# A change to a kernel

A Trainium2 kernel in Tile. Each change is traced through the code before it is run; then its result is given, and at the end why.

## The inputs

From the reference program:

~~~python
D_MODEL = 1024
BATCH = 1
SEQ = 512
DEPTH = 1
N_META = 16
D_FF = 2816
D_CONV = 512
CONV_WIDTH = 31
D_SSM = 512
SSM_GROUP = 16
N_SSM_GROUPS = D_SSM // SSM_GROUP
SSM_STATE = 64
N_BRANCHES = 2
D_IN = 2 * D_CONV + D_SSM + N_BRANCHES * D_MODEL
DT_MIN = 1e-3
DT_MAX = 1e-1
EPS = 1e-6
kernel_name = "hybrid_meta_conformer_conv_s5_gated_macaron"
~~~

The reference program's inputs, by name, type and shape:

~~~text
x: float32 [1, 512, 1024]
meta_tokens: float32 [16, 1024]
ffn1_norm: float32 [1, 1024]
ffn1_w1: float32 [1, 1024, 2816]
ffn1_w3: float32 [1, 1024, 2816]
ffn1_w2: float32 [1, 2816, 1024]
mix_norm: float32 [1, 1024]
w_in: float32 [1, 1024, 3584]
b_gate: float32 [1, 2048]
conv_dw: float32 [1, 31, 512]
conv_dw_b: float32 [1, 512]
conv_ln_g: float32 [1, 512]
conv_ln_b: float32 [1, 512]
conv_proj: float32 [1, 512, 1024]
ssm_lam_re: float32 [1, 32, 64]
ssm_lam_im: float32 [1, 32, 64]
ssm_log_dt: float32 [1, 32]
ssm_b_re: float32 [1, 32, 64, 16]
ssm_b_im: float32 [1, 32, 64, 16]
ssm_c_re: float32 [1, 32, 16, 64]
ssm_c_im: float32 [1, 32, 16, 64]
ssm_d: float32 [1, 512]
ssm_w_v: float32 [1, 512, 1024]
ssm_w_g: float32 [1, 512, 1024]
w_out: float32 [1, 1024, 1024]
ffn2_norm: float32 [1, 1024]
ffn2_w1: float32 [1, 1024, 2816]
ffn2_w3: float32 [1, 1024, 2816]
ffn2_w2: float32 [1, 2816, 1024]
final_norm: float32 [1024]
~~~

## The kernel

This version passes the check below. Parts that the changes do not touch are left out, as marked.

~~~python
import math
from contextlib import ExitStack
import concourse.bass as bass
import concourse.tile as tile
from concourse import mybir
from concourse.masks import make_identity
from concourse._compat import with_exitstack
F32 = mybir.dt.float32
F32R = mybir.dt.float32r
I32 = mybir.dt.int32
AF = mybir.ActivationFunctionType
ALU = mybir.AluOpType
P = 128
NMETA = 16
S = 512
L = S + NMETA
D = 1024
KD = D // P
FF = 2816
CHUNKS = (8, 8, 6)
DC = 512
KC = DC // P
CW = 31
G = 32
H = 16
T = 8
C = L // T
CM = NMETA // T
CX = C - CM
HALF = L // 2
EPS = 1e-6
MAGIC = float(1.5 * 2 ** 23)
# ... lines 33 to 39 left out
):
# ... lines 41 to 44 left out
     w_v, w_g, w_out, ffn2_norm, ffn2_w1, ffn2_w3, ffn2_w2) = (
# ... lines 46 to 49 left out
    V, A, PL = nc.vector, nc.scalar, nc.gpsimd
    cst = ctx.enter_context(tc.tile_pool(name="cst", bufs=1))
    hp = ctx.enter_context(tc.tile_pool(name="hp", bufs=9))
    op = ctx.enter_context(tc.tile_pool(name="op", bufs=1))
    rawp = ctx.enter_context(tc.tile_pool(name="rawp", bufs=4))
    wsp = ctx.enter_context(tc.tile_pool(name="wsp", bufs=8))
    tp = ctx.enter_context(tc.tile_pool(name="tp", bufs=2))
    rp = ctx.enter_context(tc.tile_pool(name="rp", bufs=2))
    psp = ctx.enter_context(tc.tile_pool(name="psp", bufs=6, space=bass.MemoryType.PSUM))
    psm = ctx.enter_context(tc.tile_pool(name="psm", bufs=2, space=bass.MemoryType.PSUM))
    seq = [0]
    def nm(s):
        seq[0] += 1
        return f"{s}_{seq[0]}"
    def one():
        return psp.tile([P, 512], F32, tag="pp", name=nm("pp"))
    def two():
        return [one()[:, :HALF], one()[:, :HALF]]
    def bank():
        return psm.tile([P, 512], F32, tag="pm", name=nm("pm"))
    def tmp():
        return tp.tile([P, L], F32, tag="t", name=nm("t"), bufs=4)
    def tmp2(tag="m", bufs=2):
        return tp.tile([P, L], F32, tag=tag, name=nm(tag), bufs=bufs)
    ident = cst.tile([P, P], F32, name="ident")
    make_identity(nc, ident)
    ones = cst.tile([P, P], F32, name="ones")
    V.memset(ones, 1.0)
    mhalf = cst.tile([P, 1], F32, name="mhalf")
    V.memset(mhalf, -0.5)
    def cols(ap, n, name):
        t = cst.tile([P, n], F32, name=name)
        A.dma_start(t, ap.rearrange("(k p) -> p k", p=P))
        return t
    h = [hp.tile([P, T, C], F32, tag="h", name=f"h{k}") for k in range(KD)]
    hv = [t.rearrange("p t c -> p (t c)") for t in h]
    xh = [op.tile([P, L], F32R, tag=f"xh{k}", name=f"xh{k}") for k in range(KD)]
    xl = [op.tile([P, L], F32R, tag=f"xl{k}", name=f"xl{k}") for k in range(KD)]
    def nat(ap):
        return ap.rearrange("p (c t) -> p t c", t=T)
    def halves(n):
        return [slice(j * HALF, (j + 1) * HALF) for j in range(2)] if n == L else [slice(0, n)]
    def split(hi, lo, src):
        A.copy(hi, src)
        V.tensor_tensor(lo, src, hi.bitcast(F32), op=ALU.subtract)
    def load_w(ap, nk, ncol=P):
        raw = rawp.tile([P, 8 * P], F32, tag="raw", name=nm("raw"))
        n = nk * ncol
        nc.sync.dma_start(raw[:, :n].rearrange("p (k c) -> p k c", k=nk),
                          ap.rearrange("(k p) c -> p k c", p=P))
        hi = wsp.tile([P, 8 * P], F32R, tag="w", name=nm("whi"))
        lo = wsp.tile([P, 8 * P], F32R, tag="w", name=nm("wlo"))
        split(hi[:, :n], lo[:, :n], raw[:, :n])
        return (hi[:, :n].rearrange("p (k c) -> p k c", k=nk),
                lo[:, :n].rearrange("p (k c) -> p k c", k=nk))
    def mm3(outs, w, mov, nk, off=0):
        wh, wl = w
        for k in range(nk):
            for j, (a, lo) in enumerate(((wh, 0), (wl, 0), (wh, 1))):
                for n, o in enumerate(outs):
                    nc.tensor.matmul(o, a[:, k, off:off + P], mov(k, n, lo),
                                     start=(k == 0 and j == 0), stop=(k == nk - 1 and j == 2))
    def operand(k, src, gcol, n):
        dh, dl = xh[k][:, :n], xl[k][:, :n]
        A.activation(dh, src, AF.Copy, scale=gcol)
        V.scalar_tensor_tensor(dl, src, gcol, dh.bitcast(F32), op0=ALU.mult, op1=ALU.subtract)
    class SumSq:
        def __init__(self, n):
            self.n, self.acc = n, None
        def add(self, src):
            n = self.n
            sq = tmp2("sqa", 1) if self.acc is None else tmp2("sq")
            A.activation(sq[:, :n], src, AF.Square)
            if self.acc is None:
                self.acc = sq
            else:
                PL.tensor_tensor(self.acc[:, :n], self.acc[:, :n], sq[:, :n], op=ALU.add)
        def rstd(self, n_mean):
            n = self.n
            nb = -(-n // P)
            ps = bank()
            rc = cst.tile([P, 2, 8], F32, tag="rc", name=nm("rc"), bufs=2)
            if n % P:
                V.memset(rc[:, 0, nb - 1:nb], 1.0)
            for b in range(nb):
                w = min(P, n - b * P)
                nc.tensor.matmul(ps[:w, b:b + 1], self.acc[:, b * P:b * P + w], ones[:, 0:1],
                                 start=True, stop=True)
                if b == n // P - 1:
                    V.tensor_scalar(rc[:, 0, :b + 1], ps[:, :b + 1], 1.0 / n_mean, EPS,
                                    op0=ALU.mult, op1=ALU.add)
                elif w < P:
                    V.tensor_scalar(rc[:w, 0, b:b + 1], ps[:w, b:b + 1], 1.0 / n_mean, EPS,
                                    op0=ALU.mult, op1=ALU.add)
            PL.tensor_tensor(rc[:, 1, :nb], rc[:, 0, :nb], mhalf.to_broadcast([P, nb]), op=ALU.pow)
            r = rp.tile([P, L], F32, tag="r", name=nm("r"))
            for b in range(nb):
                w = min(P, n - b * P)
                if b % 4 == 0:
                    ps = bank()
                nc.tensor.matmul(ps[:, (b % 4) * P:(b % 4) * P + w],
                                 rc[:w, 1, b:b + 1].to_broadcast([w, P]), ident[:w, :w],
                                 start=True, stop=True)
                if b % 4 == 3 or b == nb - 1:
                    lo = b // 4 * 512
                    m = b * P + w - lo
                    V.tensor_copy(r[:, lo:lo + m], ps[:, :m])
            return r
    def mov528(k, n, lo):
        return (xl if lo else xh)[k][:, n * HALF:(n + 1) * HALF]
    def mov512(k, n, lo):
        return (xl if lo else xh)[k][:, :S]
    def movx(k, n, lo):
        return (xl if lo else xh)[k].rearrange("p (t c) -> p t c", t=T)[:, :, CM:]
    def ffn_up(w1, w3, f, r, n, hidden, pre=None):
        cs = slice(f * P, (f + 1) * P)
        mov = mov528 if n == L else mov512
        t1, t2 = tmp()[:, :n], tmp()[:, :n]
        for t, w, i in ((t1, w1, 0), (t2, w3, 1)):
            wt = pre[i] if pre else load_w(w[:, cs], KD)
            ps = two() if n == L else [one()]
            mm3(ps, wt, mov, KD)
            for p, sl in zip(ps, halves(n)):
                V.tensor_tensor(t[:, sl], p, r[:, sl], op=ALU.mult)
            if i == 0:
                A.activation(t1, t1, AF.Silu)
        V.tensor_tensor(t2, t2, t1, op=ALU.mult)
        split(hidden[0], hidden[1], t2)
    class Strassen:
        def __init__(self, st, n2, b):
            self.n2, self.b = n2, b
            self.sring = st.enter_context(tc.tile_pool(name=nm("sring"), bufs=4))
            self.pring = st.enter_context(tc.tile_pool(name=nm("pring"), bufs=1))
        def operands(self, kk, src, gain, r):
            n2 = self.n2
            n = 2 * n2
            n0, n1 = slice(0, n2), slice(n2, n)
            xs = []
            for k in (kk, kk + KC):
                t = tmp2()[:, :n]
                V.scalar_tensor_tensor(t, src[k], gain[:, k:k + 1], r[:, :n],
                                       op0=ALU.mult, op1=ALU.mult)
                xs.append(t)
            xa, xb = xs
            ta, tb = tmp2("sq")[:, :n], tmp2("sq")[:, :n]
            t1, t2, t3, t4 = ta[:, n0], ta[:, n1], tb[:, n0], tb[:, n1]
            PL.tensor_tensor(t1, xa[:, n1], xa[:, n0], op=ALU.subtract)
            PL.tensor_tensor(t2, xb[:, n1], t1, op=ALU.subtract)
            PL.tensor_tensor(t3, xb[:, n1], xa[:, n1], op=ALU.subtract)
            PL.tensor_tensor(t4, xb[:, n0], t2, op=ALU.subtract)
            for name, t in (("11", xa[:, n0]), ("t2", t2), ("t1", t1), ("t3", t3),
                            ("21", xb[:, n0]), ("t4", t4), ("22", xb[:, n1])):
                split(self.b[name](kk, 0), self.b[name](kk, 1), t)
        def up(self, w1, w3, f, hid2):
            n2 = self.n2
            cs = slice(f * P, (f + 2) * P)
            n0, n1 = slice(0, n2), slice(n2, 2 * n2)
            act = None
            for w in (w1, w3):
                raw = []
                for k in range(2):
                    t = rawp.tile([P, 8 * P], F32, tag="raw", name=nm("raw"))
                    t = t.rearrange("p (k c) -> p k c", k=KC)
                    nc.sync.dma_start(t, w[k * DC:(k + 1) * DC, cs].rearrange(
                        "(k p) c -> p k c", p=P))
                    raw.append(t)
                a11, a21 = raw[0][:, :, :P], raw[0][:, :, P:]
                a12, a22 = raw[1][:, :, :P], raw[1][:, :, P:]
                s1, s2, s3, s4 = (self.sring.tile([P, KC, P], F32, tag="s", name=nm("s"))
                                  for _ in range(4))
                PL.tensor_tensor(s1, a21, a22, op=ALU.add)
                PL.tensor_tensor(s2, s1, a11, op=ALU.subtract)
                PL.tensor_tensor(s3, a11, a21, op=ALU.subtract)
                PL.tensor_tensor(s4, a12, s2, op=ALU.subtract)
                def product(a, name):
                    t = wsp.tile([P, 8 * P], F32R, tag="w", name=nm("wp"))
                    t = t.rearrange("p (j k c) -> p j k c", j=2, k=KC)
                    split(t[:, 0], t[:, 1], a)
                    ps = one()[:, :n2]
                    for k in range(KC):
                        for j, (c, lo) in enumerate(((0, 0), (1, 0), (0, 1))):
                            nc.tensor.matmul(ps, t[:, c, k, :], self.b[name](k, lo),
                                             start=(k == 0 and j == 0), stop=(k == KC - 1 and j == 2))
                    return ps
                c0, c1 = tmp()[:, :2 * n2], tmp()[:, :2 * n2]
                p1, p5, u2, u3 = (self.pring.tile([P, n2], F32, tag=t, name=nm(t))
                                  for t in ("p1", "p5", "u2", "u3"))
                c00, c01, c10, c11 = c0[:, n0], c0[:, n1], c1[:, n0], c1[:, n1]
                A.copy(p1, product(a11, "11"))
                A.copy(p5, product(s1, "t1"))
                V.tensor_tensor(c00, product(a12, "21"), p1, op=ALU.add)
                V.tensor_tensor(u2, product(s2, "t2"), p1, op=ALU.add)
                V.tensor_tensor(u3, product(s3, "t3"), u2, op=ALU.add)
                PL.tensor_tensor(c11, p5, u3, op=ALU.add)
                PL.tensor_tensor(p5, p5, u2, op=ALU.add)
                V.tensor_tensor(c10, product(a22, "t4"), u3, op=ALU.add)
                V.tensor_tensor(c01, product(s4, "22"), p5, op=ALU.add)
                if act is None:
                    A.activation(c1, c1, AF.Silu)
                    A.activation(c0, c0, AF.Silu)
                    act = c0, c1
                else:
                    for j, c in ((1, c1), (0, c0)):
                        V.tensor_tensor(c, c, act[j], op=ALU.mult)
                        split(hid2[j][0], hid2[j][1], c)
    GH = G * H
# ... lines 256 to 262 left out
    ucol = cst.tile([P, 2, G], F32, name="ucol")
    r8 = cst.tile([P, G], F32, name="r8")
    def prepare_ssm(prep):
        sm = {}
        def small(name):
            if name not in sm:
                sm[name] = prep.tile([P, G], F32, tag="s_" + name, name="s_" + name)
            return sm[name]
        def big(tag, name):
            return prep.tile([P, GH], F32, tag=tag, name=name)
        def g3d(t):
            return t.rearrange("p (g h) -> p g h", g=G)
# ... lines 275 to 278 left out
        nat = prep.tile([G, 3, P], F32, name="nat")
# ... lines 280 to 283 left out
        ldt = prep.tile([G, 1], F32, name="ldt")
# ... lines 285 to 287 left out
        ps = bank()
# ... lines 289 to 291 left out
        for j, t in enumerate((lr, li, ld)):
            V.tensor_copy(t, ps[:, j * G:(j + 1) * G])
        def ts(o, i, a, op0, b=None, op1=None):
            if op1 is None:
                V.tensor_scalar(o, i, a, None, op0=op0)
            else:
                V.tensor_scalar(o, i, a, b, op0=op0, op1=op1)
        def tt(o, a, b, op):
            V.tensor_tensor(o, a, b, op=op)
        def stt(o, a, s, b, op0, op1):
            V.scalar_tensor_tensor(o, a, s, b, op0=op0, op1=op1)
        mul, add, sub = ALU.mult, ALU.add, ALU.subtract
        nn, rr, pw = small("nn"), small("rr"), small("pw")
        ii = prep.tile([P, G], I32, name="ii")
        def exp_parts(y, em):
            ts(y, y, -87.0, ALU.max, 88.0, ALU.min)
            ts(nn, y, 1.4426950408889634, mul, MAGIC, add)
            ts(nn, nn, MAGIC, sub)
            stt(rr, nn, -0.693359375, y, mul, add)
            stt(rr, nn, 2.12194440e-4, rr, mul, add)
            cf = [1.0 / math.factorial(k) for k in range(8, 0, -1)]
            ts(em, rr, cf[0], mul)
            for c in cf[1:]:
                stt(em, em, c, rr, add, mul)
            ts(ii, nn, 127.0, add, float(2 ** 23), mul)
            V.tensor_copy(pw, ii.bitcast(F32))
# ... lines 318 to 371 left out
        def cmul(o_r, o_i, a_r, a_i, b_r, b_i):
            tt(o_r, a_r, b_r, mul)
            tt(q, a_i, b_i, mul)
            tt(o_i, a_r, b_i, mul)
            tt(den, a_i, b_r, mul)
            tt(o_r, o_r, q, sub)
            tt(o_i, o_i, den, add)
# ... lines 379 to 388 left out
        def bc(t):
            return t.unsqueeze(2).to_broadcast([P, G, H])
# ... lines 391 to 397 left out
        t1, t2 = big("b3", "bt1"), big("b4", "bt2")
        p1, p2 = big("b5", "p1"), big("b6", "p2")
        def lin(o, s1, m1, s2, m2, op, t, eng=PL, g=slice(0, G)):
            o = (o if len(o.shape) == 3 else g3d(o))[:, g]
            eng.tensor_tensor(g3d(t)[:, g], bc(s2)[:, g], g3d(m2)[:, g], op=mul)
            eng.tensor_tensor(o, bc(s1)[:, g], g3d(m1)[:, g], op=mul)
            eng.tensor_tensor(o, o, g3d(t)[:, g], op=op)
        lin(p1, fr, pb1, fi, pb2, add, t1)
        lin(p2, fr, pb2, fi, pb1, sub, t2)
        xm = prep.tile([P, G, T, H], F32, tag="q16", name="xm")
# ... lines 408 to 412 left out
        n1, n2 = (t.rearrange("p (j q) -> p j q", j=4) for t in (cn1, cn2))
# ... lines 414 to 423 left out
        V.tensor_scalar(q1, pc1, sg, None, op0=mul)
# ... lines 425 to 430 left out
        for j in range(2):
            t = prep.tile([P, 3, P + H], F32, name=f"iq{j}")
# ... lines 433 to 455 left out
        cm_ = prep.tile([P, G, T, H], F32, tag="q16", name="cmat")
        ct = [(t1, PL), (big("b5", "ct3"), V), (t2, PL)]
        for j in range(2):
            g = slice(j * G // 2, (j + 1) * G // 2)
            for l in range(T):
                t, eng = ct[l % 3]
                lin(cm_[:, :, l, :], pr[l + 1], q1, pi[l + 1], q2, add, t, eng, g)
            nc.sync.dma_start(cd[:, j * 2048:(j + 1) * 2048], cm_[:, g].rearrange("p g l h -> p (g l h)"))
    with ExitStack() as st:
        hid = st.enter_context(tc.tile_pool(name="hid1", bufs=9))
        pst = st.enter_context(ExitStack())
        prep = pst.enter_context(tc.tile_pool(name="prep", bufs=1))
        g1 = cols(ffn1_norm, KD, "g1")
        mt = rawp.tile([P, 8 * P], F32, tag="raw", name="mt")[:NMETA, :]
        A.dma_start(mt, meta_tokens)
        warm = cst.tile([P, 1], F32, name="warm")
        A.activation(warm, mhalf, AF.Silu)
        xta = prep.tile([P, 4, D], F32, tag="q16", name="xta")
        up = []
# ... lines 475 to 492 left out
        g3 = cols(ffn2_norm, KD, "g3")
        bg = cols(b_gate, 2 * KD, "bg")
        dwb = cols(conv_dw_b, KC, "dwb")
        lng = cols(conv_ln_g, KC, "lng")
        lnb = cols(conv_ln_b, KC, "lnb")
        dwn = prep.tile([CW, DC], F32, name="dwn")
        A.dma_start(dwn, conv_dw)
        dwt = cst.tile([P, KC, CW], F32, name="dwt")
        ps = bank()
# ... lines 502 to 508 left out
        f0 = 0
        ssn = SumSq(L)
        for ci, nf in enumerate(CHUNKS):
            hh, hl = [], []
            for f in range(f0, f0 + nf):
                hh.append(hid.tile([P, L], F32R, tag="hh", name=nm("hh")))
                hl.append(hid.tile([P, L], F32R, tag="hl", name=nm("hl")))
                if ci == 0:
                    ffn_up(ffn1_w1, ffn1_w3, f, r, L, (hh[-1], hl[-1]), up if f == 0 else None)
                    if f == 3:
                        prepare_ssm(prep)
                elif f % 2:
                    fast.up(ffn1_w1, ffn1_w3, f - 1, list(zip(hh, hl))[-2:])
            if ci == 0:
                pst.close()
                sop = st.enter_context(tc.tile_pool(name="sop", bufs=1))
                sums = {t: [sop.tile([P, KC, HALF], F32R, name=f"q{t}{c}") for c in "hl"]
                        for t in ("t4", "t1", "t2", "t3")}
                b = {t: lambda kk, c, o=o: o[c][:, kk, :] for t, o in sums.items()}
                for t, k0, n in (("11", 0, 0), ("21", KC, 0), ("22", KC, 1)):
                    b[t] = lambda kk, c, k0=k0, n=n: mov528(k0 + kk, n, c)
                fast = Strassen(st, HALF, b)
            last = ci == len(CHUNKS) - 1
            for k in range(KD):
                if ci == 0 and k < KC:
                    fast.operands(k, hv, g1, r)
                w = load_w(ffn1_w2[f0 * P:(f0 + nf) * P, k * P:(k + 1) * P], nf)
                ps = two()
                mm3(ps, w,
                    lambda q, n, lo: (hl if lo else hh)[q][:, n * HALF:(n + 1) * HALF], nf)
                for p, sl in zip(ps, halves(L)):
                    V.scalar_tensor_tensor(hv[k][:, sl], p, 0.5, hv[k][:, sl],
                                           op0=ALU.mult, op1=ALU.add)
                if last:
                    operand(k, hv[k], g2[:, k:k + 1], L)
                    ssn.add(hv[k])
            f0 += nf
        r = ssn.rstd(D)
    with ExitStack() as st:
        mx = st.enter_context(tc.tile_pool(name="mx", bufs=1))
        sp = st.enter_context(tc.tile_pool(name="sp", bufs=2))
        rx = r.rearrange("p (t c) -> p t c", t=T)[:, :, CM:]
        def win(col):
            return load_w(w_in[:, col * P:(col + 1) * P], KD)
        def t8(ap):
            return ap.rearrange("p (t c) -> p t c", t=T)
        def proj(col):
            w = win(col)
            ps = two()
            mm3(ps, w, mov528, KD)
            return ps
        def scaled(dst, ps):
            for p, sl in zip(ps, halves(L)):
                V.tensor_tensor(dst[:, sl], p, r[:, sl], op=ALU.mult)
        sa, sz, ub = {}, {}, {}
        et = []
        def ssm_tables(i):
            e = mx.tile([P, 2, 8, C], F32, tag=f"e{i}", name=f"e{i}")
            cur = sp.tile([P, 2, 8], F32, tag="cur", name=nm("cur"))
# ... lines 568 to 572 left out
            while m < C:
# ... lines 574 to 576 left out
                def cb(j):
                    return cur[:, j, :].unsqueeze(2).to_broadcast([P, 8, n])
# ... lines 579 to 585 left out
                if m < C:
                    w3 = sp.tile([P, 16], F32, tag="tw3", name=nm("tw3"), bufs=1).rearrange("p (a g) -> p a g", a=2)
# ... lines 588 to 593 left out
        def ssm_in(i):
            ps = proj(8 + i)
            u = tmp2()
            scaled(u, ps)
            nc.sync.dma_start(ud[i * P:(i + 1) * P, :], u)
            ut = sp.tile([P, 8, C], F32, tag="u", name=nm("u"))
            for lag in range(T):
                t = T - 1 - lag
                nc.sync.dma_start(ut[lag * H:(lag + 1) * H],
                            ud[i * P:(i + 1) * P, t * C:(t + 1) * C]
                            .rearrange("(g h) c -> h g c", h=H))
            ub[i] = ut
        def swap(dst, src):
            A.dma_start(dst[:64], src[64:])
            A.dma_start(dst[64:], src[:64])
        def f2(t):
            return t.rearrange("p g c -> p (g c)")
        def smat(name):
            return sp.tile([P, 4 * P], F32, tag="smat", name=nm(name), bufs=3)
        def ssm_state(i):
            pb = [bank(), bank()]
            for j in range(2):
                g0 = i * 8 + j * 4
                bm = smat("bm")
                nc.sync.dma_start(bm, bd[:, g0 * P:(g0 + 4) * P])
                for g in range(4):
                    nc.tensor.matmul(pb[j][:, g * C:(g + 1) * C], bm[:, g * P:(g + 1) * P],
                                     ub[i][:, j * 4 + g, :], start=True, stop=True)
            a = sp.tile([P, 8, C], F32, tag="a", name=nm("a"))
            b = sp.tile([P, 8, C], F32, tag="b", name=nm("b"))
            ec, es = et[i][:, 0], et[i][:, 1]
            for j in range(2):
                A.copy(f2(a)[:, j * HALF:(j + 1) * HALF], pb[j][:, :HALF])
            swap(b, a)
            PL.tensor_tensor(a, a, ec, op=ALU.mult)
            V.tensor_tensor(b, b, es, op=ALU.mult)
            V.tensor_tensor(a, a, b, op=ALU.add)
            z = sp.tile([P, 8, C], F32, tag="a", name=nm("z"))
            for g in range(8):
                gi = i * 8 + g
                V.tensor_tensor_scan(z[:, g, :], r8[:, gi:gi + 1].to_broadcast([P, C]), a[:, g, :],
                                     0.0, op0=ALU.mult, op1=ALU.add)
            b = sp.tile([P, 8, C], F32, tag="b", name=nm("zb"))
            swap(b, z)
            s = sp.tile([P, 8, C + 1], F32, tag="s", name=nm("s"))
            PL.memset(s[:, :, 0:1], 0.0)
            PL.tensor_tensor(z, z, ec, op=ALU.mult)
            V.tensor_tensor(b, b, es, op=ALU.mult)
            V.tensor_tensor(s[:, :, 1:], z, b, op=ALU.subtract)
            sa[i] = s
        def ssm_out(i):
            pb = [bank(), bank()]
            for j in range(2):
                g0 = i * 8 + j * 4
                tm, cm = smat("tm"), smat("cm")
                nc.sync.dma_start(tm, td[:, g0 * P:(g0 + 4) * P])
                nc.sync.dma_start(cm, cd[:, g0 * P:(g0 + 4) * P])
                for g in range(4):
                    o = pb[j][:, g * CX:(g + 1) * CX]
                    gs_ = slice(g * P, (g + 1) * P)
                    nc.tensor.matmul(o, tm[:, gs_], ub[i][:, j * 4 + g, CM:], start=True, stop=False)
                    nc.tensor.matmul(o, cm[:, gs_], sa[i][:, j * 4 + g, CM:C], start=False, stop=True)
            y = tmp2()[:, :S]
            for j in range(2):
                A.activation(y[:, j * 4 * CX:(j + 1) * 4 * CX], pb[j][:, :4 * CX],
                             AF.Gelu_apprx_tanh)
            y3 = y.rearrange("p (g c) -> p g c", g=8)
            for t in range(T):
                nc.sync.dma_start(yd[i * P:(i + 1) * P, t * CX:(t + 1) * CX]
                            .rearrange("(g h) c -> h g c", h=H), y3[t * H:(t + 1) * H])
            yf = tmp2()[:, :S]
            nc.sync.dma_start(yf, yd[i * P:(i + 1) * P, :])
            yy = mx.tile([P, 2, 8 * C], F32R, tag=f"e{i}", name=f"yy{i}")
            yh, yl = yy[:, 0, :S], yy[:, 1, :S]
            split(yh, yl, yf)
            return yh, yl
        zt, acc = {}, {}
        def conv_in(i):
            pv, pg = proj(i), proj(KC + i)
            z = mx.tile([P, 2 * T - 1, C + 2], F32, tag=f"z{i}", name=f"z{i}")
            PL.memset(z[:, :, 0:2], 0.0)
            PL.memset(z[:, :T - 1, 2:3], 0.0)
            a, b = tmp(), tmp()
            scaled(a, pg)
            A.activation(a, a, AF.Sigmoid)
            scaled(b, pv)
            V.tensor_tensor(z[:, T - 1:, 2:], t8(a), t8(b), op=ALU.mult)
            PL.tensor_copy(z[:, :T - 1, 3:], z[:, T:, 2:C + 1])
            zt[i] = z
            acc[i] = mx.tile([P, S], F32, tag=f"acc{i}", name=f"acc{i}")
# ... lines 684 to 698 left out
        def some_taps(n):
            with tc.high_priority(offset=-300):
                some_taps_(n)
        def some_taps_(n):
            for _ in range(min(n, len(taps))):
                tap(*taps.pop(0))
            for _ in range(min((n + 2) // 3, len(taps3))):
                tap(*taps3.pop(0))
        def gates(us, tags):
            res = []
            for j, u in enumerate(us):
                w = win(12 + u)
                ps = one()
                mm3([ps], w, movx, KD)
                gt = mx.tile([P, S], F32, tag=tags[j], name=nm("gate"))
                V.tensor_tensor(t8(gt), t8(ps), rx, op=ALU.mult)
                A.activation(gt, gt, AF.Sigmoid, bias=bg[:, u:u + 1])
                res.append(gt)
            return res
        def w512(w, d):
            return load_w(w[:, d * P:(d + 2) * P], KC, 2 * P)
        yhl = {}
        gs = []
        def gates_s(d):
            gs.extend(gates((KD + d, KD + d + 1), (f"gs{d}", f"gs{d + 1}")))
# ... lines 724 to 728 left out
        ssm_state(0)
        ssm_in(2)
        conv_in(1)
        ssm_state(1)
# ... lines 733 to 735 left out
        ssm_state(2)
        yhl[1] = ssm_out(1)
        conv_in(3)
        ssm_state(3)
# ... lines 740 to 764 left out
        V.tensor_tensor(sm_, acc[0], acc[1], op=ALU.add)
        V.tensor_tensor(sm_, sm_, acc[2], op=ALU.add)
        V.tensor_tensor(sm_, sm_, acc[3], op=ALU.add)
        ps = bank()
        nc.tensor.matmul(ps, ones, sm_, start=True, stop=True)
        mean = tmp2()[:, :S]
        A.mul(mean, ps, 1.0 / DC)
        sq = SumSq(S)
# ... lines 773 to 777 left out
        for i in range(KC):
            V.tensor_tensor(acc[i], acc[i], rc, op=ALU.mult)
            A.activation(acc[i], acc[i], AF.Silu, bias=lnb[:, i:i + 1], scale=lng[:, i:i + 1])
            zz = mx.tile([P, 2, S], F32R, tag=f"z{i}", name=f"zz{i}")
# ... lines 782 to 785 left out
        ml = [mx.tile([P, 2, 8 * C], F32R, tag=f"e{i}", name=f"ml{i}") for i in range(4)]
        for d in range(0, KD, 2):
# ... lines 788 to 790 left out
            for j in range(2):
# ... lines 792 to 796 left out
                m0 = mx.tile([P, S], F32R, tag=f"gs{d + j}", name=f"mh{d + j}")
# ... lines 798 to 801 left out
        hx = []
        for d in range(KD):
# ... lines 804 to 806 left out
            hd = hp.tile([P, T * C], F32, tag="h", name=f"hx{d}")[:, :S]
# ... lines 808 to 813 left out
    with ExitStack() as st:
        fin = st.enter_context(tc.tile_pool(name="fin", bufs=1))
        N2 = S // 2
        id2 = fin.tile([P, P], F32, name="id2")
        V.tensor_scalar(id2, ident, 2.0, None, op0=ALU.mult)
        def hidden(i):
            q = i % 10
            if q < 2:
                return [fin.tile([P, S], F32R, tag=f"e{q}{c}", name=nm("hid")) for c in "hl"]
            return [op.tile([P, L], F32R, tag=f"x{c}{q - 2}", name=nm("hid"))[:, :S] for c in "hl"]
        tparts = {t: [fin.tile([P, KC, N2], F32R, tag=f"q{t}{c}", name=f"q{t}{c}") for c in "hl"]
                  for t in ("11", "21", "22", "t1", "t2", "t3", "t4")}
        fast = Strassen(st, N2, {t: lambda kk, c, o=o: o[c][:, kk, :] for t, o in tparts.items()})
        f0 = 0
        for ci, nf in enumerate(CHUNKS):
            hh, hl = [], []
            for f in range(f0, f0 + nf, 2):
                hs = [hidden(f), hidden(f + 1)]
                for a, b in hs:
                    hh.append(a)
                    hl.append(b)
                if f == 0:
                    ffn_up(ffn2_w1, ffn2_w3, 0, r, S, hs[0])
                    ffn_up(ffn2_w1, ffn2_w3, 1, r, S, hs[1])
                    for kk in range(KC):
                        fast.operands(kk, hx, g3, r)
                else:
                    fast.up(ffn2_w1, ffn2_w3, f, hs)
            if ci == len(CHUNKS) - 1:
                break
            for k in range(KD):
                ps = one()
                w = load_w(ffn2_w2[f0 * P:(f0 + nf) * P, k * P:(k + 1) * P], nf)
                mm3([ps], w, lambda q, n, lo: (hl if lo else hh)[q], nf)
                V.scalar_tensor_tensor(hx[k], ps, 0.5, hx[k], op0=ALU.mult, op1=ALU.add)
            f0 += nf
        gfb = fin.tile([P, D], F32, tag="q11h", name="gfb")
        A.dma_start(gfb, final_norm.rearrange("(o d) -> o d", o=1).broadcast_to([P, D]))
        wts = []
        for q in range(nf):
            raw = rawp.tile([P, 8 * P], F32, tag="raw", name=nm("raw"))
            nc.sync.dma_start(raw, ffn2_w2[(f0 + q) * P:(f0 + q + 1) * P, :])
            if q < 3:
                a = fin.tile([P, D], F32R, tag=f"qt{q + 1}h", name=f"fh{q}")
                b = fin.tile([P, D], F32R, tag=f"qt{q + 1}l", name=f"fl{q}")
            else:
                a = wsp.tile([P, 8 * P], F32R, tag="w", name=nm("whi"))
                b = wsp.tile([P, 8 * P], F32R, tag="w", name=nm("wlo"))
            split(a, b, raw)
            wts.append((a, b))
        for m in range(4):
            tk = slice(m * P, (m + 1) * P)
            ssq = fin.tile([P, 2], F32, tag="ssq", name=nm("ssq"), bufs=2)
            rs = fin.tile([P, 2], F32, tag="rs", name=nm("rs"), bufs=2)
            o = rawp.tile([P, 8 * P], F32, tag="raw", name=nm("o"))
# ... lines 869 to 888 left out
_INS = ["x", "meta_tokens", "ffn1_norm", "ffn1_w1", "ffn1_w3", "ffn1_w2", "mix_norm", "w_in",
# ... lines 890 to 892 left out
def kernel(**inputs):
# ... lines 894 to 900 left out
    for name in _INS:
        a = _np.ascontiguousarray(inputs[name])
        arrays[f"in_{name}_dram"] = a
        args.append(nc.dram_tensor(f"in_{name}_dram", a.shape, _mybir.dt.from_np(a.dtype), kind="ExternalInput").ap())
    args.append(nc.dram_tensor("out_0_dram", (1, S, D), _mybir.dt.float32, kind="ExternalOutput").ap())
# ... lines 906 to 910 left out
~~~

## The check

Each version is built for the chip and then run in the instruction-level simulator with its race detector on. The run must end, and the outputs must be finite and agree with the reference within bounds. A version can fail by a data race, a semaphore race, a deadlock, NaN or inf, wrong values, a read of memory that it has not written, or a refusal by the build. The simulator fills memory that was never written with NaN and refuses most reads of bytes that still belong to an earlier tile. Tile gives a tile its slot at its first write; tiles of one tag take their slots in the order in which the code first writes them, while other ready work may be reordered; a deadlock over slots is found when the kernel is built.

## Change 1, to the kernel above

~~~diff
--- before.py
+++ after.py
@@ -17,7 +17,6 @@
 D = 1024
 KD = D // P
 FF = 2816
-CHUNKS = (8, 8, 6)
 DC = 512
 KC = DC // P
 CW = 31
@@ -52,7 +51,7 @@
     hp = ctx.enter_context(tc.tile_pool(name="hp", bufs=9))
     op = ctx.enter_context(tc.tile_pool(name="op", bufs=1))
     rawp = ctx.enter_context(tc.tile_pool(name="rawp", bufs=4))
-    wsp = ctx.enter_context(tc.tile_pool(name="wsp", bufs=8))
+    wsp = ctx.enter_context(tc.tile_pool(name="wsp", bufs=7))
     tp = ctx.enter_context(tc.tile_pool(name="tp", bufs=2))
     rp = ctx.enter_context(tc.tile_pool(name="rp", bufs=2))
     psp = ctx.enter_context(tc.tile_pool(name="psp", bufs=6, space=bass.MemoryType.PSUM))
@@ -161,7 +160,7 @@
         return (xl if lo else xh)[k][:, :S]
     def movx(k, n, lo):
         return (xl if lo else xh)[k].rearrange("p (t c) -> p t c", t=T)[:, :, CM:]
-    def ffn_up(w1, w3, f, r, n, hidden, pre=None):
+    def ffn_up(w1, w3, f, r, n, take, pre=None):
         cs = slice(f * P, (f + 1) * P)
         mov = mov528 if n == L else mov512
         t1, t2 = tmp()[:, :n], tmp()[:, :n]
@@ -173,85 +172,147 @@
                 V.tensor_tensor(t[:, sl], p, r[:, sl], op=ALU.mult)
             if i == 0:
                 A.activation(t1, t1, AF.Silu)
-        V.tensor_tensor(t2, t2, t1, op=ALU.mult)
-        split(hidden[0], hidden[1], t2)
+        take(t2, t1)
     class Strassen:
-        def __init__(self, st, n2, b):
-            self.n2, self.b = n2, b
-            self.sring = st.enter_context(tc.tile_pool(name=nm("sring"), bufs=4))
+        def __init__(self, st, n2):
+            self.n2 = n2
+            self.sring = st.enter_context(tc.tile_pool(name=nm("sring"), bufs=3))
             self.pring = st.enter_context(tc.tile_pool(name=nm("pring"), bufs=1))
-        def operands(self, kk, src, gain, r):
-            n2 = self.n2
-            n = 2 * n2
-            n0, n1 = slice(0, n2), slice(n2, n)
-            xs = []
-            for k in (kk, kk + KC):
-                t = tmp2()[:, :n]
-                V.scalar_tensor_tensor(t, src[k], gain[:, k:k + 1], r[:, :n],
-                                       op0=ALU.mult, op1=ALU.mult)
-                xs.append(t)
-            xa, xb = xs
-            ta, tb = tmp2("sq")[:, :n], tmp2("sq")[:, :n]
+        def moving(self, xa, xb, put):
+            n0, n1 = slice(0, self.n2), slice(self.n2, 2 * self.n2)
+            ta, tb = tmp2("sq")[:, :2 * self.n2], tmp2("sq")[:, :2 * self.n2]
             t1, t2, t3, t4 = ta[:, n0], ta[:, n1], tb[:, n0], tb[:, n1]
             PL.tensor_tensor(t1, xa[:, n1], xa[:, n0], op=ALU.subtract)
             PL.tensor_tensor(t2, xb[:, n1], t1, op=ALU.subtract)
             PL.tensor_tensor(t3, xb[:, n1], xa[:, n1], op=ALU.subtract)
             PL.tensor_tensor(t4, xb[:, n0], t2, op=ALU.subtract)
-            for name, t in (("11", xa[:, n0]), ("t2", t2), ("t1", t1), ("t3", t3),
-                            ("21", xb[:, n0]), ("t4", t4), ("22", xb[:, n1])):
-                split(self.b[name](kk, 0), self.b[name](kk, 1), t)
-        def up(self, w1, w3, f, hid2):
+            for name, t in (("11", xa[:, n0]), ("21", xb[:, n0]), ("22", xb[:, n1]),
+                            ("t1", t1), ("t2", t2), ("t3", t3), ("t4", t4)):
+                put(name, t)
+        def stationary(self, views, kc):
+            raw = []
+            for v in views:
+                t = rawp.tile([P, 8 * P], F32, tag="raw", name=nm("raw"))
+                t = t[:, :kc * 2 * P].rearrange("p (k c) -> p k c", k=kc)
+                nc.sync.dma_start(t, v)
+                raw.append(t)
+            a11, a21 = raw[0][:, :, :P], raw[0][:, :, P:]
+            a12, a22 = raw[1][:, :, :P], raw[1][:, :, P:]
+            s1, s2, s3, s4 = (self.sring.tile([P, KC * P], F32, tag="s", name=nm("s"))
+                              [:, :kc * P].rearrange("p (k c) -> p k c", k=kc) for _ in range(4))
+            PL.tensor_tensor(s1, a21, a22, op=ALU.add)
+            PL.tensor_tensor(s2, s1, a11, op=ALU.subtract)
+            PL.tensor_tensor(s3, a11, a21, op=ALU.subtract)
+            PL.tensor_tensor(s4, a12, s2, op=ALU.subtract)
+            return {"11": a11, "t1": s1, "21": a12, "t2": s2, "t3": s3, "t4": a22, "22": s4}
+        def product(self, a, b, name, kc):
+            t = wsp.tile([P, 8 * P], F32R, tag="w", name=nm("wp"))
+            t = t[:, :2 * kc * P].rearrange("p (j k c) -> p j k c", j=2, k=kc)
+            split(t[:, 0], t[:, 1], a[name])
+            ps = one()[:, :self.n2]
+            def run(ks=range(kc)):
+                for k in ks:
+                    for j, (c, lo) in enumerate(((0, 0), (1, 0), (0, 1))):
+                        nc.tensor.matmul(ps, t[:, c, k, :], b[name](k, lo),
+                                         start=(k == 0 and j == 0), stop=(k == kc - 1 and j == 2))
+                return ps
+            return run
+        def parts(self):
+            return (self.pring.tile([P, self.n2], F32, tag=t, name=nm(t))
+                    for t in ("p1", "p5", "u2", "u3"))
+        def up(self, w1, w3, f, b, take):
             n2 = self.n2
             cs = slice(f * P, (f + 2) * P)
             n0, n1 = slice(0, n2), slice(n2, 2 * n2)
             act = None
             for w in (w1, w3):
-                raw = []
-                for k in range(2):
-                    t = rawp.tile([P, 8 * P], F32, tag="raw", name=nm("raw"))
-                    t = t.rearrange("p (k c) -> p k c", k=KC)
-                    nc.sync.dma_start(t, w[k * DC:(k + 1) * DC, cs].rearrange(
-                        "(k p) c -> p k c", p=P))
-                    raw.append(t)
-                a11, a21 = raw[0][:, :, :P], raw[0][:, :, P:]
-                a12, a22 = raw[1][:, :, :P], raw[1][:, :, P:]
-                s1, s2, s3, s4 = (self.sring.tile([P, KC, P], F32, tag="s", name=nm("s"))
-                                  for _ in range(4))
-                PL.tensor_tensor(s1, a21, a22, op=ALU.add)
-                PL.tensor_tensor(s2, s1, a11, op=ALU.subtract)
-                PL.tensor_tensor(s3, a11, a21, op=ALU.subtract)
-                PL.tensor_tensor(s4, a12, s2, op=ALU.subtract)
-                def product(a, name):
-                    t = wsp.tile([P, 8 * P], F32R, tag="w", name=nm("wp"))
-                    t = t.rearrange("p (j k c) -> p j k c", j=2, k=KC)
-                    split(t[:, 0], t[:, 1], a)
-                    ps = one()[:, :n2]
-                    for k in range(KC):
-                        for j, (c, lo) in enumerate(((0, 0), (1, 0), (0, 1))):
-                            nc.tensor.matmul(ps, t[:, c, k, :], self.b[name](k, lo),
-                                             start=(k == 0 and j == 0), stop=(k == KC - 1 and j == 2))
-                    return ps
+                a = self.stationary([w[k * DC:(k + 1) * DC, cs].rearrange("(k p) c -> p k c", p=P)
+                                     for k in range(2)], KC)
+                def run(name):
+                    return self.product(a, b, name, KC)()
                 c0, c1 = tmp()[:, :2 * n2], tmp()[:, :2 * n2]
-                p1, p5, u2, u3 = (self.pring.tile([P, n2], F32, tag=t, name=nm(t))
-                                  for t in ("p1", "p5", "u2", "u3"))
+                p1, p5, u2, u3 = self.parts()
                 c00, c01, c10, c11 = c0[:, n0], c0[:, n1], c1[:, n0], c1[:, n1]
-                A.copy(p1, product(a11, "11"))
-                A.copy(p5, product(s1, "t1"))
-                V.tensor_tensor(c00, product(a12, "21"), p1, op=ALU.add)
-                V.tensor_tensor(u2, product(s2, "t2"), p1, op=ALU.add)
-                V.tensor_tensor(u3, product(s3, "t3"), u2, op=ALU.add)
+                A.copy(p1, run("11"))
+                A.copy(p5, run("t1"))
+                V.tensor_tensor(c00, run("21"), p1, op=ALU.add)
+                V.tensor_tensor(u2, run("t2"), p1, op=ALU.add)
+                V.tensor_tensor(u3, run("t3"), u2, op=ALU.add)
                 PL.tensor_tensor(c11, p5, u3, op=ALU.add)
                 PL.tensor_tensor(p5, p5, u2, op=ALU.add)
-                V.tensor_tensor(c10, product(a22, "t4"), u3, op=ALU.add)
-                V.tensor_tensor(c01, product(s4, "22"), p5, op=ALU.add)
+                V.tensor_tensor(c10, run("t4"), u3, op=ALU.add)
+                V.tensor_tensor(c01, run("22"), p5, op=ALU.add)
                 if act is None:
                     A.activation(c1, c1, AF.Silu)
                     A.activation(c0, c0, AF.Silu)
                     act = c0, c1
-                else:
-                    for j, c in ((1, c1), (0, c0)):
-                        V.tensor_tensor(c, c, act[j], op=ALU.mult)
-                        split(hid2[j][0], hid2[j][1], c)
+            take(c0, act[0])
+            take(c1, act[1])
+        def down(self, w2, f0, nf, b, d, ho, first):
+            n2, kc = self.n2, nf // 2
+            v = w2[f0 * P:(f0 + nf) * P, d * P:(d + 2) * P].rearrange(
+                "(k j p) c -> j p k c", j=2, p=P)
+            a = self.stationary([v[0], v[1]], kc)
+            n0, n1 = slice(0, n2), slice(n2, 2 * n2)
+            h00, h01, h10, h11 = ho[0][:, n0], ho[0][:, n1], ho[1][:, n0], ho[1][:, n1]
+            p1, p5, u2, u3 = self.parts()
+            names = ("11", "21", "22", "t1", "t2", "t3", "t4")
+            early = {}
+            if first:
+                for name in names[:6]:
+                    early[name] = self.product(a, b, name, kc)
+                    early[name](range(kc - 1))
+            def run(name):
+                if name in early:
+                    return early[name](range(kc - 1, kc))
+                return self.product(a, b, name, kc)()
+            def add(eng, o, x):
+                eng.tensor_tensor(o, x, o, op=ALU.add)
+            A.copy(p1, run("11"))
+            add(PL, h00, p1)
+            add(V, h00, run("21"))
+            add(V, h01, run("22"))
+            A.copy(p5, run("t1"))
+            V.tensor_tensor(u2, run("t2"), p1, op=ALU.add)
+            add(PL, p5, u2)
+            add(PL, h01, p5)
+            ps = run("t3")
+            V.tensor_tensor(u3, ps, u2, op=ALU.add)
+            add(PL, h11, p5)
+            add(V, h11, ps)
+            add(V, h10, run("t4"))
+            add(PL, h10, u3)
+    def operands(fast, kk, src, gain, r, b):
+        n = 2 * fast.n2
+        xs = []
+        for k in (kk, kk + KC):
+            t = tmp2()[:, :n]
+            V.scalar_tensor_tensor(t, src[k], gain[:, k:k + 1], r[:, :n], op0=ALU.mult, op1=ALU.mult)
+            xs.append(t)
+        fast.moving(*xs, lambda name, t: split(b[name](kk, 0), b[name](kk, 1), t))
+    class Hidden:
+        def __init__(self, slot, n, fast=None):
+            self.slot, self.n, self.fast = slot, n, fast
+            self.hl = []
+            self.b = {}
+            self.held = None
+        def take(self, c, g):
+            V.tensor_tensor(c, c, g, op=ALU.mult)
+            self.hl.append([self.slot()[:, :self.n] for _ in range(2)])
+            split(*self.hl[-1], c)
+        def take_half(self, c, g):
+            V.scalar_tensor_tensor(c, c, 0.5, g, op0=ALU.mult, op1=ALU.mult)
+            if self.held is None:
+                self.held = c
+                return
+            pair, self.held = (self.held, c), None
+            self.fast.moving(*pair, self.put)
+        def put(self, name, t):
+            o = self.slot()[:, :self.n].rearrange("p (c n) -> p c n", c=2)
+            split(o[:, 0], o[:, 1], t)
+            self.b.setdefault(name, []).append(o)
+        def moving(self):
+            return {name: lambda k, lo, o=o: o[k][:, lo] for name, o in self.b.items()}
     GH = G * H
     kd = tc.dram_tile([H, G * (2 * T - 1) * H], F32, name="kd")
     kdv = kd.rearrange("h (g l k) -> h g l k", g=G, l=2 * T - 1)
@@ -462,7 +523,7 @@
                 lin(cm_[:, :, l, :], pr[l + 1], q1, pi[l + 1], q2, add, t, eng, g)
             nc.sync.dma_start(cd[:, j * 2048:(j + 1) * 2048], cm_[:, g].rearrange("p g l h -> p (g l h)"))
     with ExitStack() as st:
-        hid = st.enter_context(tc.tile_pool(name="hid1", bufs=9))
+        hid = st.enter_context(tc.tile_pool(name="hid1", bufs=21))
         pst = st.enter_context(ExitStack())
         prep = pst.enter_context(tc.tile_pool(name="prep", bufs=1))
         g1 = cols(ffn1_norm, KD, "g1")
@@ -495,7 +556,7 @@
         dwb = cols(conv_dw_b, KC, "dwb")
         lng = cols(conv_ln_g, KC, "lng")
         lnb = cols(conv_ln_b, KC, "lnb")
-        dwn = prep.tile([CW, DC], F32, name="dwn")
+        dwn = prep.tile([P, DC], F32, tag="b8", name="dwn")[:CW, :]
         A.dma_start(dwn, conv_dw)
         dwt = cst.tile([P, KC, CW], F32, name="dwt")
         ps = bank()
@@ -508,38 +569,41 @@
         r = ss.rstd(D)
         f0 = 0
         ssn = SumSq(L)
-        for ci, nf in enumerate(CHUNKS):
-            hh, hl = [], []
-            for f in range(f0, f0 + nf):
-                hh.append(hid.tile([P, L], F32R, tag="hh", name=nm("hh")))
-                hl.append(hid.tile([P, L], F32R, tag="hl", name=nm("hl")))
-                if ci == 0:
-                    ffn_up(ffn1_w1, ffn1_w3, f, r, L, (hh[-1], hl[-1]), up if f == 0 else None)
+        def slot():
+            return hid.tile([P, L], F32R, tag="hd", name=nm("hd"))
+        for ci, (nf, quick) in enumerate(((8, False), (2, False), (6, True), (6, True))):
+            hd = Hidden(slot, L)
+            if ci == 0:
+                for f in range(nf):
+                    ffn_up(ffn1_w1, ffn1_w3, f, r, L, hd.take, up if f == 0 else None)
                     if f == 3:
                         prepare_ssm(prep)
-                elif f % 2:
-                    fast.up(ffn1_w1, ffn1_w3, f - 1, list(zip(hh, hl))[-2:])
-            if ci == 0:
                 pst.close()
                 sop = st.enter_context(tc.tile_pool(name="sop", bufs=1))
                 sums = {t: [sop.tile([P, KC, HALF], F32R, name=f"q{t}{c}") for c in "hl"]
                         for t in ("t4", "t1", "t2", "t3")}
-                b = {t: lambda kk, c, o=o: o[c][:, kk, :] for t, o in sums.items()}
+                bx = {t: lambda kk, c, o=o: o[c][:, kk, :] for t, o in sums.items()}
                 for t, k0, n in (("11", 0, 0), ("21", KC, 0), ("22", KC, 1)):
-                    b[t] = lambda kk, c, k0=k0, n=n: mov528(k0 + kk, n, c)
-                fast = Strassen(st, HALF, b)
-            last = ci == len(CHUNKS) - 1
+                    bx[t] = lambda kk, c, k0=k0, n=n: mov528(k0 + kk, n, c)
+                fast = Strassen(st, HALF)
+            else:
+                hd.fast = fast
+                for f in range(f0, f0 + nf, 2):
+                    fast.up(ffn1_w1, ffn1_w3, f, bx, hd.take_half if quick else hd.take)
             for k in range(KD):
                 if ci == 0 and k < KC:
-                    fast.operands(k, hv, g1, r)
-                w = load_w(ffn1_w2[f0 * P:(f0 + nf) * P, k * P:(k + 1) * P], nf)
-                ps = two()
-                mm3(ps, w,
-                    lambda q, n, lo: (hl if lo else hh)[q][:, n * HALF:(n + 1) * HALF], nf)
-                for p, sl in zip(ps, halves(L)):
-                    V.scalar_tensor_tensor(hv[k][:, sl], p, 0.5, hv[k][:, sl],
-                                           op0=ALU.mult, op1=ALU.add)
-                if last:
+                    operands(fast, k, hv, g1, r, bx)
+                if quick:
+                    if k % 2 == 0:
+                        fast.down(ffn1_w2, f0, nf, hd.moving(), k, hv[k:k + 2], k == 0)
+                else:
+                    w = load_w(ffn1_w2[f0 * P:(f0 + nf) * P, k * P:(k + 1) * P], nf)
+                    ps = two()
+                    mm3(ps, w, lambda q, n, lo: hd.hl[q][lo][:, n * HALF:(n + 1) * HALF], nf)
+                    for p, sl in zip(ps, halves(L)):
+                        V.scalar_tensor_tensor(hv[k][:, sl], p, 0.5, hv[k][:, sl],
+                                               op0=ALU.mult, op1=ALU.add)
+                if ci == 3:
                     operand(k, hv[k], g2[:, k:k + 1], L)
                     ssn.add(hv[k])
             f0 += nf
@@ -726,17 +790,21 @@
         ssm_in(0)
         ssm_in(1)
         conv_in(0)
-        ssm_state(0)
+        with tc.high_priority():
+            ssm_state(0)
         ssm_in(2)
         conv_in(1)
-        ssm_state(1)
+        with tc.high_priority():
+            ssm_state(1)
         ssm_in(3)
         yhl[0] = ssm_out(0)
         conv_in(2)
-        ssm_state(2)
+        with tc.high_priority():
+            ssm_state(2)
         yhl[1] = ssm_out(1)
         conv_in(3)
-        ssm_state(3)
+        with tc.high_priority():
+            ssm_state(3)
         gates_s(0)
         yhl[2] = ssm_out(2)
         gates_s(2)
@@ -816,37 +884,36 @@
         N2 = S // 2
         id2 = fin.tile([P, P], F32, name="id2")
         V.tensor_scalar(id2, ident, 2.0, None, op0=ALU.mult)
-        def hidden(i):
-            q = i % 10
-            if q < 2:
-                return [fin.tile([P, S], F32R, tag=f"e{q}{c}", name=nm("hid")) for c in "hl"]
-            return [op.tile([P, L], F32R, tag=f"x{c}{q - 2}", name=nm("hid"))[:, :S] for c in "hl"]
+        sc = [0]
+        def slot():
+            q = sc[0] % 21
+            sc[0] += 1
+            if q < 5:
+                return fin.tile([P, S], F32R, tag=f"e{q}", name=nm("hd"))
+            q -= 5
+            return op.tile([P, L], F32R, tag=f"x{'hl'[q % 2]}{q // 2}", name=nm("hd"))[:, :S]
         tparts = {t: [fin.tile([P, KC, N2], F32R, tag=f"q{t}{c}", name=f"q{t}{c}") for c in "hl"]
                   for t in ("11", "21", "22", "t1", "t2", "t3", "t4")}
-        fast = Strassen(st, N2, {t: lambda kk, c, o=o: o[c][:, kk, :] for t, o in tparts.items()})
+        bx = {t: lambda kk, c, o=o: o[c][:, kk, :] for t, o in tparts.items()}
+        fast = Strassen(st, N2)
         f0 = 0
-        for ci, nf in enumerate(CHUNKS):
-            hh, hl = [], []
+        for nf in (6, 6, 6, 4):
+            hd = Hidden(slot, S, fast)
+            take = hd.take if nf == 4 else hd.take_half
             for f in range(f0, f0 + nf, 2):
-                hs = [hidden(f), hidden(f + 1)]
-                for a, b in hs:
-                    hh.append(a)
-                    hl.append(b)
                 if f == 0:
-                    ffn_up(ffn2_w1, ffn2_w3, 0, r, S, hs[0])
-                    ffn_up(ffn2_w1, ffn2_w3, 1, r, S, hs[1])
+                    ffn_up(ffn2_w1, ffn2_w3, 0, r, S, take)
+                    ffn_up(ffn2_w1, ffn2_w3, 1, r, S, take)
                     for kk in range(KC):
-                        fast.operands(kk, hx, g3, r)
+                        operands(fast, kk, hx, g3, r, bx)
                 else:
-                    fast.up(ffn2_w1, ffn2_w3, f, hs)
-            if ci == len(CHUNKS) - 1:
+                    fast.up(ffn2_w1, ffn2_w3, f, bx, take)
+            if nf == 4:
                 break
-            for k in range(KD):
-                ps = one()
-                w = load_w(ffn2_w2[f0 * P:(f0 + nf) * P, k * P:(k + 1) * P], nf)
-                mm3([ps], w, lambda q, n, lo: (hl if lo else hh)[q], nf)
-                V.scalar_tensor_tensor(hx[k], ps, 0.5, hx[k], op0=ALU.mult, op1=ALU.add)
+            for k in range(0, KD, 2):
+                fast.down(ffn2_w2, f0, nf, hd.moving(), k, hx[k:k + 2], k == 0)
             f0 += nf
+        hh, hl = zip(*hd.hl)
         gfb = fin.tile([P, D], F32, tag="q11h", name="gfb")
         A.dma_start(gfb, final_norm.rearrange("(o d) -> o d", o=1).broadcast_to([P, D]))
         wts = []
~~~

### Trace

1. The diff, hunk by hunk.
- `CHUNKS` goes. ffn1 chunks become 8, 2, 6, 6 and ffn2 chunks 6, 6, 6, 4.
- Pool `wsp`, tag `w`: 8 slots to 7.
- `ffn_up` ends in `take(t2, t1)`.
- `Strassen`: `sring` 4 slots to 3; `moving`, `stationary`, `product`, `parts`, `up` and a new `down` that updates `h` or `hx` in place. `product` uses tags `w` and `pp`.
- `operands` leaves the class; new class `Hidden`.
- `hid1`: two tags of 9 slots become one tag `hd` with 21.
- `dwn` moves to tag `b8` of `prep`.
- The ffn1 loop is rewritten with `quick` chunks calling `fast.down`.
- `ssm_state` calls go under `tc.high_priority()`.
- The final phase has `slot()` rotating over 21 tags (5 `e`, 16 `x`), a new loop, and `hh, hl = zip(*hd.hl)`.

2. Space. A `[P, L]` F32R tile is 528*4 = 2112 B. `hid1` grows from 18 to 21 tiles, +6336 B. `wsp` loses 4096 B. While `prep` is open, `dwn` gives back 2048 B if `b8` already exists (its other uses are in left-out lines): net +192 B. After `prep` closes, `sring` loses 2048 B: again +192 B. In the final phase `e` grows by 2048 B and `wsp` and `sring` lose 6144 B. The full total cannot be formed with lines left out; the growth is tiny.

3. Do chunk sums match FF? 8+2+6+6 = 22 and 6+6+6+4 = 22, and 22*128 = 2816. The last ffn2 chunk has nf = 4, f0 = 18, so the tail loop `for q in range(nf)` reads rows up to 22*P. `hh, hl` come from four `take` calls, two tiles each. Closed.

4. Slots of `hd`. Chunk 0 writes 8*2 = 16 tiles, chunk 1 writes 4 (20 in all). Chunk 2 has three pairs with seven `put` tiles each: 21, the first on the free slot, the rest on slots released by the down passes of chunks 0 and 1, all earlier in the code. Chunk 3 needs 21 released by chunk 2's `down`, also earlier. No consumer lies behind the writer that waits. Closed.

5. Final-phase slots. `ffn_up` 0 and 1 read `xh`, `xl` through `mov512`. `take_half` holds the first block and starts `moving` only after the second, so the seven puts (q = 0..6, of which 5 and 6 are `xh0`, `xl0`) follow all those reads in the code. The held `t2` is one of four `t` tiles across the two calls: 2+2 = 4. Closed.

6. Algebra of `down`. With rows f and f+1 as B1 and B2, `t1` = B12-B11, `t2` = B22-t1, `t3` = B22-B12, `t4` = B21-t2. The view `(k j p) c -> j p k c` gives v[0] the even blocks and v[1] the odd ones, matching the pairs. h00 gets P1+P("21"); h01 gets P("22")+p5+u2; h11 gets p5+u2 and then `ps` of t3; h10 gets t4+u3. These are the Winograd sums, and the 0.5 is in `take_half`. The values agree. `u3` and `h11` both read the PSUM tile with one PSUM input each on VectorE; the GpSimd instructions read only SBUF tiles, as the Trainium skill's PSUM page requires.

7. `early` in the first `down`: six products open, kc = 3, each runs k = 0,1, then `range(2, 3)`. The start flag is at k 0, j 0 and stop at k 2, j 2. Each has its own `pp` tile, so six groups sit in six banks. Six `w` tiles of 7 are live; the seventh serves `t4`. Its `pp` slot comes from `11`, evacuated by `A.copy(p1, run("11"))`. Taken alone, these counts are enough.

8. `sring` has 3 slots for four tiles. Is that enough in `up`? `stationary` writes s1, s2, s3, then `s4 = a12 - s2`. s4's first write needs one of s1..s3 released. s1 is last read by the split of product `t1`. In `up` the order of products is 11, t1, 21, t2, t3, t4, 22. The `w` tiles are first written in that order: w(11), w(t1); the latter needs only s1. So s1 is released, PL writes s4, and product `22` comes last. `PL.tensor_tensor(s4, ...)` stands earlier in code, but other ready work may pass it. `up` progresses.

9. Does the same hold in `down`? There the map is `"22": s4`, `"t1": s1`, `"t2": s2`, `"t3": s3`. The first `down` (ci = 2, k = 0) walks `names[:6]` = 11, 21, 22, t1, t2, t3. The first write of each `w` tile is the `A.copy(hi, src)` in `split`.
- w(11) reads a11 and w(21) reads a12: both ready.
- w(22) reads s4, so it waits for PL's write of s4.
- s4 waits for a slot of tag `s`, held by s1, s2 and s3.
- s1 is released after the split into w(t1), s2 after w(t2), s3 after w(t3).
- w(t1), w(t2), w(t3) share tag `w` with w(22) and are coded after it, so their first writes come after w(22)'s.
So s4 waits for w(t1), w(t2) or w(t3), each of which waits for w(22), which waits for s4. A cycle.

10. Can anything break it? A free `w` slot does not: the order in the tag binds, not the count. Reordering of ready work does not, since w(t1) is not allowed before w(22). Do older `s` tiles matter? The previous `up` released all its tiles, so s1..s3 simply fill the three slots. Could s2 go early? It is read by s4 itself and by w(t2). Could s3? Its reader is w(t3), also after 22. PSUM tag `pp` adds the same order. The cycle holds whatever the priorities.

11. Without `early`, for k = 2, 4, 6, the order is run("11"), run("21"), run("22"), then run("t1"): the same cycle. The ffn2 `down` calls repeat it. Before the change, `sring` had four slots and s4 never waited on its siblings.

12. Remaining places. `high_priority` around `ssm_state` changes only scheduling order; its slots `a`, `b` and `s` are consumed in code order. `dwn` in `b8` has the size GH*4 = 2048 B = DC*4 and its reader is in left-out lines next to it; no fault is shown there.

13. Weighing. Values, PSUM groups and hidden slots close. The one fault is s4 on three `sring` slots while `down` wants product `22` before `t1`, `t2` and `t3`. It depends on no timing, and a cycle over slots is found while building, before any value is computed. The forecast is a deadlock reported at build; the residual doubt is how strictly the order in tag `w` is kept.

Verdict before the run: it deadlocks (chance of passing: 10 in 100).

### Result

The version deadlocked.

~~~text
DeadlockException: Deadlock detected!
Tile s_510_3718 (needed by I-3722, InstTensorTensor from kernel.py::206) is waiting for a slot of tag 's' of pool 'sring_168' (bufs=3); all of that tag's slots are held by s_507_3715, s_508_3716, s_509_3717.
Tile raw_554_3953 (needed by I-3954, InstDMACopy from kernel.py::197) is waiting for a slot of tag 'raw' of pool 'rawp' (bufs=4); all of that tag's slots are held by raw_506_3713, raw_529_3831, raw_530_3833, raw_553_3951.
If the tiles on a line above must be live at the same time, raise bufs= for their tag or give some of them another tag.
  line 973, in kernel: with _tile.TileContext(nc, schedule_with_timeline_sim=True) as tc:
~~~

## Trying a fix

Steps 9 and 11 found it. `s_510_3718` is `s4`; `s_507_3715`, `s_508_3716`, `s_509_3717` are `s1`, `s2`, `s3`. `raw_506_3713` holds `a12`, which `s4` reads, so the `rawp` line follows. Product "t1" must precede "22" in both orders of `down`; a fourth slot would undo the saving.

~~~diff
--- before.py
+++ after.py
@@ -257,5 +257,5 @@
             h00, h01, h10, h11 = ho[0][:, n0], ho[0][:, n1], ho[1][:, n0], ho[1][:, n1]
             p1, p5, u2, u3 = self.parts()
-            names = ("11", "21", "22", "t1", "t2", "t3", "t4")
+            names = ("11", "21", "t1", "22", "t2", "t3", "t4")
             early = {}
             if first:
@@ -272,6 +272,6 @@
             add(PL, h00, p1)
             add(V, h00, run("21"))
+            A.copy(p5, run("t1"))
             add(V, h01, run("22"))
-            A.copy(p5, run("t1"))
             V.tensor_tensor(u2, run("t2"), p1, op=ALU.add)
             add(PL, p5, u2)
~~~

The split of "t1" reads `s1` without needing `s4`, so `s1` is released, `s4` takes its slot, and "22" follows, as in `up`. The first six names still hold the same products, so six `pp` banks and seven `w` slots suffice. The sums keep their terms, and no space is added. The remaining risk is a fault the deadlock hid: the raised priority of `ssm_state`, or the left-out tail. None shows in the printed lines. Chance of passing: 85 in 100.

The patched version passed the check.

The run confirms that the cycle is gone in both orders of `down`, and that the space total, the raised priority and the tail pass the check; it was not run on a chip. The patch cures the fault for the check and keeps `bufs=3`; the ffn2 calls share `down`. "Product "t1" must precede "22"" is too strong: "t3" before "22" would also free a slot, that of `s3`. No run tested either hunk alone.

## Why change 1 failed

The rule that decides is the slot rule stated with the check: a tile gets its slot at its first write, and tiles of one tag are first written in code order. A tile that waits in one tag therefore must not hold up, through a second tag, every tile whose consumption would free a slot for it; one that is not held up is enough. Before the change `sring` had four slots, enough for s1 to s4 at once, and there was no `down`; `up` keeps "22" last.

On a chip. The build stops while the instructions are being ordered, so no program exists and nothing reaches a chip.

The trace in hindsight. Steps 8, 9 and 11 decided it, and the cycle that they find holds. Step 9 is wrong only where it counts w(t2) among the tiles that could free a slot for `s4`: `s4` itself reads `s2`, as step 10 says, so only the slot of `s1` or `s3` can serve it. Recounted: 6336 - 4096 - 2048 = 192 B; 21 `put` tiles per quick chunk. The message settles the doubt in step 13 about how strictly the order in tag `w` is kept, since `s4` never obtained a slot. Steps 2 and 12 rest on left-out lines for `b8` and the reader of `dwn`. The build of the failing version stopped before any value was computed, so it tested none of the values that steps 6 and 7 argue for; the patched version leaves those lines as they are apart from the order of "t1" and "22", and it passed.

To carry over. When a pool loses a slot and its tiles are consumed through a second tag with its own write order, check in every caller that a tile able to release a slot is consumed before the tile that waits for it. Here `up` had the safe order and `down` did not.
